# Gated convolution and spatial-gating block with normalised input and output projections

A Trainium2 kernel in Tile, and a series of changes to it. Each change is traced through the code, then its result is given.

The kernel normalises its input, projects it through 24 weight units of seven block products each, and splits the operands of both projections into a high and a low part for the products on TensorE. The unit steps run seven slots each; between the two halves of a slot's products and at the slot's end, `pump` takes convolution and layer-norm items from `fill` as long as the estimate `est["dve"]` stays below `est["pe"]` plus a margin. Nearly all working tiles share tag "u" with `NU` slots, and each slot passes on when its tile's accesses are over. Intermediate results go to DRAM tiles, with most stores held in `outq` until `slot_end` issues them, and come back by loads. An output loop over three column groups then forms the second projection, the residual and the final norm; waits generated from the recorded accesses order the engines.

## The inputs

The reference program's inputs, by name, type and shape:

~~~text
x_prompt: float32 [1, 1024, 1024]
x_sample: float32 [8, 1, 1024]
state_conv: float32 [1, 8, 30, 1024]
norm_g: float32 [1, 1024]
w_in: float32 [1, 1024, 6144]
conv_w: float32 [1, 31, 1024]
conv_b: float32 [1, 1024]
a_ln_g: float32 [1, 1024]
a_ln_b: float32 [1, 1024]
b_ln_g: float32 [1, 1024]
b_ln_b: float32 [1, 1024]
w_s: float32 [1, 8, 128, 128]
b_s: float32 [1, 8, 128]
w_out: float32 [1, 2048, 1024]
final_g: float32 [1024]
~~~

## The kernel

This version passes the check below.

~~~python
from collections import deque
from contextlib import ExitStack
import concourse.bass as bass
import concourse.tile as tile
from concourse import mybir
from concourse._compat import with_exitstack
from concourse.masks import make_identity
F32 = mybir.dt.float32
F32R = mybir.dt.float32r
AF = mybir.ActivationFunctionType
ALU = mybir.AluOpType
D = 1024
NP_ = 1024
NS = 8
NT = NP_ + NS
KT = 8
PW = 258
NG = 3
GWS = (384, 384, 264)
GO = (0, 384, 768)
WDS = ((128, 128, 128), (128, 128, 128), (128, 128, 8))
GS = tuple(slice(o, o + w) for o, w in zip(GO, GWS))
CW = 31
H = CW - 1
EPS = 1e-6
GT = 8
NU = 51
MMT = 0.118
PRODS = (((1, 0), "nB11", "a"), ((1, 1), "nT3", "e"), ((2, 0), "T2", "b"), ((2, 1), "nB21", "a"),
         ((3, 0), "T1", "b"), ((3, 1), "nT4", "c"), ((4, 0), "nB22", "b"))
@with_exitstack
def body(ctx, tc, xT, w_in, w_out, state, stateT, conv_w, vecs, wsT, w00, b_s,
         yT, csT, cs_s, cv_p, cv_s):
    nc = tc.nc
    cpool = ctx.enter_context(tc.tile_pool(name="cpool", bufs=1))
    pool = ctx.enter_context(tc.tile_pool(name="pool", bufs=1))
    psp = ctx.enter_context(tc.tile_pool(name="psp", bufs=1, space=bass.MemoryType.PSUM))
    dpool = ctx.enter_context(tc.tile_pool(name="dpool", bufs=1, space=bass.MemoryType.DRAM))
    def U(shape, name, dt=F32):
        return pool.tile(shape, dt, tag="u", name=name, bufs=NU)
    def PS(tag, name):
        return psp.tile([128, 2, 512], F32, tag="p" + tag, name=name, bufs=1)
    def C(shape, name, dt=F32):
        return cpool.tile(shape, dt, name=name)
    def DR(shape, name):
        return dpool.tile(shape, F32, tag=name, name=name, bufs=1)
    V = nc.vector
    A = nc.scalar
    T = nc.tensor
    G = nc.gpsimd
    SP = nc.sync
    ident = C([128, 128], "ident")
    make_identity(nc, ident)
    ones_m = C([128, 128], "ones_m")
    G.memset(ones_m, 1.0 / D)
    nhalf = C([128, 16], "nhalf")
    G.memset(nhalf, -0.5)
    vec = C([128, 7, 8], "vec")
    cw = C([128, 8, CW], "cw")
    w00t = C([8, 8], "w00t")
    dW = C([8, 8, 8], "dW")
    csmp = C([128, 8, 8], "csmp")
    xrs = C([128, 2, 12], "xrs")
    st6 = C([128, 8, 4, 6], "st6")
    st6s = C([8, 2, 6], "st6s")
    mv = C([128, 9, 2], "mv")
    rs = C([128, 3, 9], "rs")
    CB, AG, AB, BG, BB, NGC, FG = range(7)
    est = {"pe": 0.0, "dve": 0.0}
    def dve(c):
        est["dve"] = max(est["dve"], est["pe"]) + c
    fill = deque()
    outq = deque()
    slotno = [0]
    opened = []
    def later(fn, wait=2):
        outq.append((slotno[0] + wait, fn))
    def pump(margin=1.0, pe_ok=False):
        while fill and est["dve"] < est["pe"] + margin:
            kind, cost, fn = fill[0]
            if kind == "bar":
                if not opened:
                    return
                fill.popleft()
                continue
            if kind == "pe" and not pe_ok:
                return
            fill.popleft()
            fn()
            if kind == "pe":
                est["pe"] += cost
            else:
                dve(cost)
    def slot_end():
        slotno[0] += 1
        while outq and outq[0][0] <= slotno[0]:
            outq.popleft()[1]()
    units = [(n[0], int(n[1])) for n in ("P0 P1 v0 v1 P2 v2 v3 P3 G0 B0 P4 B1 B2 P5 B3 P6 B4 B5 P7 B6 B7 G1 G2 G3"
                                         ).split()]
    mts = {"P": lambda k: (k, 8 + k), "v": lambda j: (32 + 2 * j, 33 + 2 * j), "B": lambda h: (24 + h, 40 + h),
           "G": lambda q: (16 + 2 * q, 17 + 2 * q)}
    N_U = len(units)
    R, HL = {}, {}
    def wload(u, i):
        kind, k = units[u]
        m0, m1 = mts[kind](k)
        half, mt, kh = {1: (0, m0, 0), 2: (1, m0, 1), 3: (1, m1, 1), 4: (1, m1, 0)}[i]
        R[u, i] = U([128, 2, 512], f"R{u}_{i}")
        SP.dma_start(R[u, i][:, half, :], w_in[mt, :, 4 * kh:4 * kh + 4, :].rearrange("p k n -> p (k n)"))
    SUMS = {"S1": ((3, 0), (4, 1), (3, 1)), "S3": ((1, 1), (1, 0), (4, 1)), "S2": ((2, 0), (1, 0), (3, 0)),
            "S4": ((4, 0), (2, 1), (2, 0))}
    def wsum(u, name):
        (oi, oh), (ai, ah), (bi, bh) = SUMS[name]
        V.tensor_tensor(out=R[u, oi][:, oh, :], in0=R[u, ai][:, ah, :], in1=R[u, bi][:, bh, :], op=ALU.add)
        dve(0.62)
    def wsplit(u, i):
        if i == 4:
            t = U([128, 2, 512], f"HL{u}_4", F32R)
            h, l, r = t[:, 0:1, :], t[:, 1:2, :], R[u, 4][:, 0:1, :]
        else:
            h = U([128, 2, 512], f"H{u}_{i}", F32R)
            l = U([128, 2, 512], f"L{u}_{i}", F32R)
            r = R[u, i]
        HL[u, i] = (h, l)
        A.activation(h, r, AF.Copy)
        V.tensor_tensor(out=l, in0=r, in1=h, op=ALU.subtract)
        dve(0.62 if i == 4 else 1.15)
    X = {}
    F = {}
    xr = {}
    def load_x(p, q):
        X[p, q] = U([128, 2, 2, PW], f"x{p}_{q}")
        SP.dma_start(X[p, q].rearrange("p t a c -> p t (a c)"),
                     xT[256 * q:256 * q + 256, 2 * PW * p:2 * PW * (p + 1)].rearrange("(t p) s -> p t s", p=128))
    CH = tuple((128 * i, n) for i, n in enumerate((128, 128, 2)))
    def stat_x(p, q, ps):
        sq = U([128, 2, 2, PW], f"xsq{p}_{q}")
        A.activation(sq, X[p, q], AF.Square)
        for t in range(2):
            for a in range(2):
                for i, (o, n) in enumerate(CH):
                    c = 3 * a + i
                    T.matmul(ps[:n, 0, c:c + 1], lhsT=sq[:, t, a, o:o + n], rhs=ones_m[:, :1],
                             start=(q == 0 and t == 0 and c == 0), stop=(q == 3 and t == 1),
                             skip_group_check=True)
    def rstd_x(p, ps):
        for (n, a) in ((128, 0), (128, 1), (2, 2)):
            V.tensor_scalar(out=xrs[:n, p, a:a + 4:3], in0=ps[:n, 0, a:a + 4:3], scalar1=EPS, scalar2=None, op0=ALU.add)
            G.tensor_tensor(out=xrs[:n, p, 6 + a:6 + a + 4:3], in0=xrs[:n, p, a:a + 4:3], in1=nhalf[:n, :2],
                            op=ALU.pow)
    def bcast_x(p, ps):
        for a in range(2):
            for i, (o, n) in enumerate(CH):
                c = 6 + 3 * a + i
                T.matmul(ps[:, a, o:o + n], lhsT=xrs[:n, p, c:c + 1].to_broadcast([n, 128]), rhs=ident[:n, :n],
                         start=True, stop=True)
        xr[p] = U([128, 2, PW], f"xr{p}")
        A.activation(xr[p], ps[:, :, :PW], AF.Copy)
    def scale_x(p, q):
        for t in range(2):
            V.scalar_tensor_tensor(out=X[p, q][:, t], in0=X[p, q][:, t],
                                   scalar=vec[:, NGC, 2 * q + t:2 * q + t + 1], in1=xr[p], op0=ALU.mult, op1=ALU.mult)
        dve(1.3)
    raw = {}
    def xform(p, name):
        h = U([128, 4, PW], f"h{name}_{p}", F32R)
        l = U([128, 4, PW], f"l{name}_{p}", F32R)
        F[name, p] = (h, l)
        if name in ("nB11", "nB21", "nB22"):
            kh, a = {"nB11": (0, 0), "nB21": (1, 0), "nB22": (1, 1)}[name]
            for j in range(2):
                src = X[p, 2 * kh + j][:, :, a, :]
                hv = h[:, 2 * j:2 * j + 2, :]
                A.activation(hv, src, AF.Copy, scale=-1.0)
                V.scalar_tensor_tensor(out=l[:, 2 * j:2 * j + 2, :], in0=src, scalar=-1.0, in1=hv, op0=ALU.mult,
                                       op1=ALU.subtract)
            dve(1.3)
            return
        t = U([128, 4, PW], f"t{name}_{p}")
        for j in range(2):
            tj = t[:, 2 * j:2 * j + 2, :]
            B11, B12 = (X[p, j][:, :, a, :] for a in range(2))
            B21, B22 = (X[p, 2 + j][:, :, a, :] for a in range(2))
            x0, x1, op = {"nT3": lambda: (B12, B22, ALU.subtract),
                          "T2": lambda: (B11, raw["nT3"][:, 2 * j:2 * j + 2, :], ALU.subtract),
                          "T1": lambda: (B12, B11, ALU.subtract),
                          "nT4": lambda: (B21, raw["T2"][:, 2 * j:2 * j + 2, :], ALU.subtract)}[name]()
            V.tensor_tensor(out=tj, in0=x0, in1=x1, op=op)
        raw[name] = t
        A.activation(h, t, AF.Copy)
        V.tensor_tensor(out=l, in0=t, in1=h, op=ALU.subtract)
        dve(2.4)
    Z = {}
    def prod(i, lanes, kts):
        (wi, wh), name, bank = PRODS[i]
        z = Z[bank]
        for kt in kts:
            cs = slice(kt * 128, kt * 128 + 128)
            for (we, xe) in ((0, 0), (0, 1), (1, 0)):
                for s, (u, p) in enumerate(lanes):
                    first = bank in "ae" and i < 2 and kt == 0 and we == 0 and xe == 0
                    T.matmul(z[:, s, :PW], lhsT=HL[u, wi][we][:, wh, cs], rhs=F[name, p][xe][:, kt, :],
                             start=first, stop=(kt == 3 and we == 1), skip_group_check=True)
                    est["pe"] += MMT
    row = {}
    def spots(lanes, tiles, z, lohi):
        def block(t, s):
            return t[:, s:s + NT].rearrange("q (a b c) -> q a b c", a=2, b=2)
        if lanes[0][0] == lanes[1][0]:
            t, s = tiles[lanes[0][0]]
            return [(slice(0, 2), z[:, :, :PW], block(t, s)[:, :, lohi, :])]
        return [(slice(i, i + 1), z[:, i:i + 1, :PW], block(*tiles[u])[:, p:p + 1, lohi, :])
                for i, (u, p) in enumerate(lanes)]
    FUNC = {"P": AF.Sigmoid, "v": AF.Copy, "B": AF.Silu, "G": AF.Silu}
    def rows(lanes, r):
        for u, p in lanes:
            if (u, r) not in row:
                kind, k = units[u]
                if r == 0 and kind == "P":
                    row[u, r] = (U([128, H + NT], f"apad{k}"), H)
                else:
                    row[u, r] = (U([128, NT], f"row{r}_{u}"), 0)
        return {u: row[u, r] for u, p in lanes}
    def evac0(lanes, z, lohi):
        kind = units[lanes[0][0]][0]
        if kind in "PB":
            r1 = rows(lanes, 1)
            for (sl, src, dst), (_, _, g) in zip(spots(lanes, rows(lanes, 0), z, lohi), spots(lanes, r1, z, lohi)):
                V.scalar_tensor_tensor(out=dst, in0=src, scalar=-1.0, in1=g, op0=ALU.mult, op1=ALU.mult)
            dve(0.66)
            return
        for sl, src, dst in spots(lanes, rows(lanes, 0), z, lohi):
            A.activation(dst, src, FUNC[kind], scale=-1.0)
    def evac1(lanes, z, p7, lohi):
        kind = units[lanes[0][0]][0]
        for sl, src, dst in spots(lanes, rows(lanes, 1), z, lohi):
            V.tensor_tensor(out=dst, in0=src, in1=p7[:, sl, :], op=ALU.add)
            if kind != "v":
                A.activation(dst, dst, FUNC[kind])
        dve(0.62)
    cD = [DR([128, NT], f"cD{k}") for k in range(8)]
    ccD = [DR([128, NT], f"ccD{k}") for k in range(8)]
    sgD = [DR([128, NT], f"sgD{k}") for k in range(8)]
    mbD = [DR([128, NT], f"mbD{k}") for k in range(8)]
    vD = [DR([128, 8, 2, 128], f"vD{j}") for j in range(4)]
    wcD = DR([128, 8, 2, 128], "wcD")
    vsD = DR([8, D], "vsD")
    Ssum = [None]
    cc = {}
    def acc_item(k):
        def acc():
            c = cc.pop(k)
            if k == 0:
                Ssum[0] = U([128, NT], "ssum")
                G.dma_start(Ssum[0], c)
            else:
                G.dma_start(Ssum[0], c, accum_op=ALU.add)
            G.dma_start(cD[k], c)
        fill.append(("dve", 0.0, acc))
    def conv_items(k, ap):
        st = {}
        def start():
            c = U([128, NT], f"c{k}")
            cc[k] = c
            st["c"] = c
            st["b"] = U([128, NP_], f"accb{k}")
            A.activation(c[:, :NP_], ap[:, 0:NP_], AF.Identity, scale=cw[:, k, 0:1],
                         bias=vec[:, CB, k:k + 1])
            A.activation(st["b"], ap[:, 1:1 + NP_], AF.Copy, scale=cw[:, k, 1:2])
            V.scalar_tensor_tensor(out=c[:, NP_:], in0=ap[:, H + NP_:H + NT], scalar=cw[:, k, H:CW],
                                   in1=csmp[:, k, :], op0=ALU.mult, op1=ALU.add)
        fill.append(("dve", 0.15, start))
        def tap(j):
            def f():
                o = st["c"][:, :NP_] if j % 2 == 0 else st["b"]
                V.scalar_tensor_tensor(out=o, in0=ap[:, j:j + NP_], scalar=cw[:, k, j:j + 1],
                                       in1=o, op0=ALU.mult, op1=ALU.add)
            return f
        def gtap(j):
            def f():
                p = U([128, NP_], f"prod{k}_{j}")
                A.activation(p, ap[:, j:j + NP_], AF.Copy, scale=cw[:, k, j:j + 1])
                if j < CW - GT + 2:
                    st["g", j % 2] = p
                else:
                    G.dma_start(st["g", j % 2], p, accum_op=ALU.add)
            return f
        for j in range(2, CW - GT):
            fill.append(("dve", 1.2, tap(j)))
            if j % 2 == 0 and j // 2 <= GT:
                fill.append(("dve", 0.0, gtap(CW - GT + j // 2 - 1)))
            if j == 8 and k:
                acc_item(k - 1)
        def fin():
            c = st["c"]
            V.tensor_tensor(out=c[:, :NP_], in0=c[:, :NP_], in1=st["b"], op=ALU.add)
            for e in range(2):
                G.dma_start(c[:, :NP_], st.pop(("g", e)), accum_op=ALU.add)
        fill.append(("dve", 1.15, fin))
    ln = {}
    lnc = {}
    def ln_items():
        acc_item(7)
        def lnload(k):
            lnc[k] = U([128, NT], f"lc{k}")
            SP.dma_start(lnc[k], cD[k])
        def mean():
            ln["m"] = U([128, NT], "lnmean")
            p = PS("e", "lnm")
            for q in range(2):
                T.matmul(p[:, q, :], lhsT=ones_m, rhs=Ssum[0][:, 512 * q:512 * q + 512], start=True, stop=True)
            A.activation(ln["m"][:, :NP_].rearrange("p (a b) -> p a b", a=2), p, AF.Copy)
            p = PS("e", "lnms")
            T.matmul(p[:, 0, :NS], lhsT=ones_m, rhs=Ssum[0][:, NP_:], start=True, stop=True)
            A.activation(ln["m"][:, NP_:], p[:, 0, :NS], AF.Copy)
            ln["q"] = U([128, NT], "lnq")
            lnload(0)
            lnload(1)
            dve(2.0)
        fill.append(("pe", 2.0, mean))
        def cen(k):
            def f():
                c = lnc[k]
                if k < 6:
                    lnload(k + 2)
                V.tensor_tensor(out=c, in0=c, in1=ln["m"], op=ALU.subtract)
                if k == 0:
                    A.activation(ln["q"], c, AF.Square)
                else:
                    ln["s", k] = U([128, NT], f"lns{k}")
                    A.activation(ln["s", k], c, AF.Square)
                later(lambda: SP.dma_start(ccD[k], lnc.pop(k)), 1)
            return f
        def qacc(k):
            def f():
                V.tensor_tensor(out=ln["q"], in0=ln["q"], in1=ln.pop(("s", k)), op=ALU.add)
            return f
        for k in range(8):
            fill.append(("dve", 1.15, cen(k)))
            if k >= 2:
                fill.append(("dve", 1.15, qacc(k - 1)))
        fill.append(("dve", 1.15, qacc(7)))
        def var():
            p = PS("e", "lnv")
            for c in range(9):
                n = 128 if c < 8 else NS
                T.matmul(p[:n, 0, c:c + 1], lhsT=ln["q"][:, 128 * c:128 * c + n], rhs=ones_m[:, :1],
                         start=True, stop=True)
            V.tensor_scalar(out=rs[:, 0, :8], in0=p[:, 0, :8], scalar1=EPS, scalar2=None, op0=ALU.add)
            V.tensor_scalar(out=rs[:NS, 0, 8:9], in0=p[:NS, 0, 8:9], scalar1=EPS, scalar2=None, op0=ALU.add)
            G.tensor_tensor(out=rs[:, 1, :8], in0=rs[:, 0, :8], in1=nhalf[:, :8], op=ALU.pow)
            G.tensor_tensor(out=rs[:NS, 1, 8:9], in0=rs[:NS, 0, 8:9], in1=nhalf[:NS, :1], op=ALU.pow)
            ln["v"] = True
        fill.append(("pe", 2.0, var))
        fill.append(("bar", 0.0, None))
        fill.append(("pe", 2.5, ln_bc))
        for k in range(8):
            fill.append(("dve", 1.15, lambda k=k: mixa_norm(k)))
            if k:
                fill.append(("dve", 1.6, lambda k=k - 1: mixa_gate(k)))
        fill.append(("dve", 1.6, lambda: mixa_gate(7)))
    def ln_bc():
        ln["r"] = U([128, NT], "lnr")
        p = PS("e", "lnb")
        for c in range(8):
            T.matmul(p[:, c // 4, 128 * (c % 4):128 * (c % 4) + 128], lhsT=rs[:, 1, c:c + 1].to_broadcast([128, 128]),
                     rhs=ident, start=True, stop=True)
        A.activation(ln["r"][:, :NP_].rearrange("p (a b) -> p a b", a=2), p, AF.Copy)
        p = PS("e", "lnbs")
        T.matmul(p[:, 0, :NS], lhsT=rs[:NS, 1, 8:9].to_broadcast([NS, 128]), rhs=ident[:NS, :NS], start=True, stop=True)
        A.activation(ln["r"][:, NP_:], p[:, 0, :NS], AF.Copy)
        for k in range(3):
            mixa_load(k)
    mixa = {}
    def mixa_load(k):
        while outq:
            slot_end()
        mixa[k] = U([128, NT], f"ma{k}")
        SP.dma_start(mixa[k], ccD[k])
        ln["g", k] = U([128, NT], f"sg{k}")
        SP.dma_start(ln["g", k], sgD[k])
    def mixa_norm(k):
        V.tensor_tensor(out=mixa[k], in0=mixa[k], in1=ln["r"], op=ALU.mult)
        A.activation(mixa[k], mixa[k], AF.Silu, scale=vec[:, AG, k:k + 1], bias=vec[:, AB, k:k + 1])
        if k < 5:
            mixa_load(k + 3)
    def mixa_gate(k):
        V.tensor_tensor(out=mixa[k], in0=mixa[k], in1=ln.pop(("g", k)), op=ALU.mult)
        prep_m(0, 0, k)
    vs_ = {}
    def v_work(j, vts):
        va = [U([128, 4, 256], f"va{j}_{q}") for q in range(2)]
        if j == 0:
            vs_["t"] = U([NS, D], "vsm")
        def part(e):
            def f():
                p = PS("e", f"vp{j}_{e}").rearrange("p q (c d) -> p q c d", c=4)
                for c in range(8):
                    T.transpose(p[:, c // 4, c % 4, :], vts[e][:, 128 * c:128 * c + 128], ident)
                for q in range(2):
                    A.activation(va[q][:, :, 128 * e:128 * e + 128], p[:, q], AF.Copy)
                est["pe"] += 0.88
            return f
        def smp():
            p = PS("e", f"vps{j}")
            for e in range(2):
                T.transpose(p[:NS, 0, 128 * e:128 * e + 128], vts[e][:, NP_:], ident)
            A.activation(vs_["t"][:, 256 * j:256 * j + 256], p[:NS, 0, :256], AF.Copy)
            est["pe"] += 0.22
            for c in range(8):
                V.bn_stats(st6[:, c, j, :], va[c // 4][:, c % 4, :])
            dve(8 * 0.35)
            def st():
                SP.dma_start(cv_p[:, 256 * j:256 * j + 256], va[1][:, 3, :])
                for q in range(2):
                    SP.dma_start(vD[j][:, 4 * q:4 * q + 4].rearrange("p c e d -> p c (e d)"), va[q])
            later(st)
            if j == 3:
                v_aggr()
        return [part(0), part(1), smp]
    def v_aggr():
        later(lambda: SP.dma_start(cv_s, vs_["t"]), 0)
        for c in range(8):
            V.bn_aggr(mv[:, c, :], st6[:, c, :, :])
        for q in range(2):
            V.bn_stats(st6s[:, q, :], vs_["t"][:, 512 * q:512 * q + 512])
        V.bn_aggr(mv[:NS, 8, :], st6s)
        dve(4.0)
        for (n, a, b) in ((128, 0, 8), (NS, 8, 9)):
            V.tensor_scalar(out=rs[:n, 0, a:b], in0=mv[:n, a:b, 1], scalar1=EPS, scalar2=None, op0=ALU.add)
            G.tensor_tensor(out=rs[:n, 1, a:b], in0=rs[:n, 0, a:b], in1=nhalf[:n, :b - a], op=ALU.pow)
        for (n, a, b) in ((128, 0, 8), (NS, 8, 9)):
            V.scalar_tensor_tensor(out=rs[:n, 2, a:b], in0=mv[:n, a:b, 0], scalar=-1.0, in1=rs[:n, 1, a:b],
                                   op0=ALU.mult, op1=ALU.mult)
        vs_["n"] = U([NS, D], "vsn")
        A.activation(vs_["n"], vs_["t"], AF.Identity, scale=rs[:NS, 1, 8:9], bias=rs[:NS, 2, 8:9])
        later(lambda: SP.dma_start(vsD, vs_.pop("n")))
    vh, wc = {}, {}
    def v_load(h):
        if h < 8:
            j, e = divmod(h, 2)
            vh[h] = U([128, 8, 128], f"vh{h}")
            SP.dma_start(vh[h], vD[j][:, :, e, :])
            wc[h] = pool.tile([128, 3, 128], F32, tag="wc", name=f"wc{h}", bufs=2)
            SP.dma_start(wc[h][:, 0:2, :], wcD[:, h])
            SP.dma_start(wc[h][:NS, 2, :], vsD[:, 128 * h:128 * h + 128])
    def v_norm(h, cs):
        for c in cs:
            A.activation(vh[h][:, c, :], vh[h][:, c, :], AF.Identity, scale=rs[:, 1, c:c + 1],
                         bias=rs[:, 2, c:c + 1])
    t2 = {}
    def gate_work(h):
        t = U([128, NT], f"t2_{h}")
        t2[h] = t
        def main():
            p = PS("e", f"gp{h}")
            for c in range(8):
                T.matmul(p[:, c // 4, 128 * (c % 4):128 * (c % 4) + 128], lhsT=vh[h][:, c, :], rhs=wc[h][:, 0, :],
                         start=True, stop=True)
            V.scalar_tensor_tensor(
                out=t[:, :NP_].rearrange("p (c d) -> p c d", c=8), in0=p.rearrange("p q (c d) -> p (q c) d", c=4),
                scalar=vec[:, BG, h:h + 1], in1=wc[h][:, 1:2, :].to_broadcast([128, 8, 128]),
                op0=ALU.mult, op1=ALU.add)
            dve(1.2)
            est["pe"] += 1.8
        def smp():
            p = PS("e", f"gs{h}")
            T.matmul(p[:, 0, :NS], lhsT=wc[h][:NS, 2, :], rhs=dW[:, h, :], start=True, stop=True)
            V.scalar_tensor_tensor(
                out=t[:, NP_:], in0=p[:, 0, :NS], scalar=vec[:, BG, h:h + 1],
                in1=wc[h][:, 1, 0:1].to_broadcast([128, NS]), op0=ALU.mult, op1=ALU.add)
            dve(0.15)
            est["pe"] += 0.22
            vh.pop(h)
            wc.pop(h)
        return [main, smp]
    def finish(u):
        kind, k = units[u]
        r0, r1 = row.pop((u, 0))[0], row.pop((u, 1))[0]
        if kind == "P":
            V.memset(r0[:, :H], 0.0)
            later(lambda: SP.dma_start(csT[128 * k:128 * k + 128, :], r0[:, NP_:]), 1)
            conv_items(k, r0)
            if k == 7:
                ln_items()
            return []
        if kind == "v":
            return v_work(k, (r0, r1))
        if kind == "B":
            V.tensor_tensor(out=r0, in0=r0, in1=t2.pop(k), op=ALU.mult)
            dve(1.15)
            later(lambda: SP.dma_start(mbD[k], r0), 1)
            return []
        later(lambda: SP.dma_start(sgD[2 * k], r0), 1)
        later(lambda: SP.dma_start(sgD[2 * k + 1], r1), 1)
        return []
    m_, mr = {}, {}
    yt = {}
    osq = {}
    po = {}
    ow = [(g, half, nt) for g in range(NG) for half in (1, 0) for nt in range(8)]
    wr, wh, wl = {}, {}, {}
    def load_w(s):
        if s < len(ow):
            g, half, nt = ow[s]
            wr[s] = U([128, KT * 128], f"wr{s}")
            SP.dma_start(wr[s], w_out[half, nt].rearrange("p k n -> p (k n)"))
    def split_w(s):
        if s < len(ow):
            r = wr.pop(s)
            wh[s] = U([128, KT * 128], f"wh{s}", F32R)
            A.activation(wh[s], r, AF.Copy)
            wl[s] = U([128, KT * 128], f"wl{s}", F32R)
            V.tensor_tensor(out=wl[s], in0=r, in1=wh[s], op=ALU.subtract)
            dve(1.15)
    def load_m(g, q):
        mr[g, q] = U([128, 2, GWS[g]], f"mr{g}_{q}")
        for e in range(2):
            SP.dma_start(mr[g, q][:, e, :], mbD[2 * q + e][:, GS[g]])
    def prep_m(g, half, kt):
        if kt % 2 == 0:
            h = U([128, 2, GWS[g]], f"mh{g}{half}{kt}", F32R)
            l = U([128, 2, GWS[g]], f"ml{g}{half}{kt}", F32R)
            for e in range(2):
                m_[g, half, kt + e] = (h[:, e, :], l[:, e, :])
            if half:
                src = mr.pop((g, kt // 2))
        elif half:
            return
        if not half:
            h, l = m_[g, half, kt]
            src = mixa[kt][:, GS[g]]
        A.activation(h, src, AF.Copy)
        V.tensor_tensor(out=l, in0=src, in1=h, op=ALU.subtract)
        dve(0.45 * (1 + half))
    def mmo(s, kts):
        g, half, nt = ow[s]
        z = po[g, nt]
        for kt in kts:
            cs = slice(kt * 128, kt * 128 + 128)
            for (w, e) in ((wh[s], 0), (wh[s], 1), (wl[s], 0)):
                T.matmul(z, lhsT=w[:, cs], rhs=m_[g, half, kt][e],
                         start=(half == 1 and kt == 0 and e == 0 and w is wh[s]),
                         stop=(half == 0 and kt == KT - 1 and w is wl[s]), skip_group_check=True)
                est["pe"] += 0.1568
    def load_xr(g):
        for q in range(4):
            yt[g, q] = U([128, 2, GWS[g]], f"yt{g}_{q}")
            SP.dma_start(yt[g, q], xT[256 * q:256 * q + 256, GS[g]].rearrange("(t p) s -> p t s", p=128))
    def evac_o(g, nt):
        y = yt[g, nt // 2][:, nt % 2, :]
        V.tensor_tensor(out=y, in0=po.pop((g, nt)), in1=y, op=ALU.add)
        if nt == 0:
            osq[g] = U([128, 2, GWS[g]], f"osq{g}")
        q = osq[g]
        A.activation(q[:, min(nt, 1), :], y, AF.Square)
        if 0 < nt < 7 + (g < 2):
            V.tensor_tensor(out=q[:, 0, :], in0=q[:, 0, :], in1=q[:, 1, :], op=ALU.add)
        dve(0.9)
    CHS = tuple(tuple((128 * c, n) for c, n in enumerate(w)) for w in WDS)
    def stat_o(g, tag):
        p = PS(tag, f"ov{g}")
        es = (0,) if g < 2 else (0, 1)
        for c, (o, n) in enumerate(CHS[g]):
            for e in es:
                T.matmul(p[:n, 0, c:c + 1], lhsT=osq[g][:, e, o:o + n], rhs=ones_m[:, :1], start=e == 0,
                         stop=e == es[-1])
        for c0, c1, n in ((0, 3, 128),) if g < 2 else ((0, 2, 128), (2, 3, NS)):
            V.tensor_scalar(out=rs[:n, 0, c0:c1], in0=p[:n, 0, c0:c1], scalar1=EPS, scalar2=None, op0=ALU.add)
            G.tensor_tensor(out=rs[:n, 1, c0:c1], in0=rs[:n, 0, c0:c1], in1=nhalf[:n, :c1 - c0], op=ALU.pow)
    def bcast_o(g, tag):
        p = PS(tag, f"ob{g}")
        for c, (o, n) in enumerate(CHS[g]):
            T.matmul(p[:, 0, o:o + n], lhsT=rs[:n, 1, c:c + 1].to_broadcast([n, 128]), rhs=ident[:n, :n],
                     start=True, stop=True)
        po[g, "r"] = p[:, 0, :GWS[g]]
    def norm_o(g, nts):
        for nt in nts:
            y = yt[g, nt // 2][:, nt % 2, :]
            V.scalar_tensor_tensor(out=y, in0=y, scalar=vec[:, FG, nt:nt + 1], in1=po[g, "r"], op0=ALU.mult,
                                   op1=ALU.mult)
            def put(nt=nt, y=y):
                SP.dma_start(yT[128 * nt:128 * nt + 128, GS[g]], y)
            if g < 2:
                oq.append(put)
            else:
                put()
            dve(0.5)
    oq = deque()
    def spatial_a():
        wst = U([128, 8, 128], "wst")
        SP.dma_start(wst, wsT)
        SP.dma_start(w00t, w00.to_broadcast([8, 8]))
        bsb = U([128, 8, 128], "bsb")
        SP.dma_start(bsb, b_s.to_broadcast([128, 8, 128]))
        stt = [U([128, 4, 8, H], f"stt{q}") for q in range(2)]
        for q in range(2):
            SP.dma_start(stt[q], stateT[:, 4 * q:4 * q + 4])
        SP.dma_start(cs_s, state[:, 1:, :])
        return wst, bsb, stt
    def spatial_b(stt):
        for q in range(2):
            ks = slice(4 * q, 4 * q + 4)
            V.tensor_tensor(out=stt[q], in0=stt[q], in1=cw[:, ks, None, :H].to_broadcast([128, 4, 8, H]), op=ALU.mult)
            V.tensor_reduce(out=csmp[:, ks], in_=stt[q], axis=mybir.AxisListType.X, op=ALU.add)
        V.tensor_tensor(out=csmp, in0=csmp, in1=vec[:, CB, :, None].to_broadcast([128, 8, 8]), op=ALU.add)
        V.tensor_tensor(out=dW, in0=ident[:8, None, :8].to_broadcast([8, 8, 8]),
                        in1=w00t[:, :, None].to_broadcast([8, 8, 8]), op=ALU.mult)
        dve(5.0)
    def spatial_c(wst, bsb):
        G.affine_select(out=wst, in_=wst, pattern=[[0, 8], [1, 128]], compare_op=ALU.is_ge, fill=0.0,
                        base=0, channel_multiplier=-1)
        cg = U([128, 8, 128], "cg")
        p = PS("e", "rsum")
        for q in range(2):
            T.matmul(p[:, q, :], lhsT=ones_m, rhs=wst[:, 4 * q:4 * q + 4, :], start=True, stop=True)
        est["pe"] += 1.72
        for h in range(8):
            V.tensor_scalar(out=cg[:, h, :], in0=p[:, h // 4, 128 * (h % 4):128 * (h % 4) + 128],
                            scalar1=vec[:, BB, h:h + 1], scalar2=float(D), op0=ALU.mult, op1=ALU.mult)
        V.tensor_tensor(out=cg, in0=cg, in1=bsb, op=ALU.add)
        dve(3.0)
        def st():
            SP.dma_start(wcD[:, :, 0, :], wst)
            SP.dma_start(wcD[:, :, 1, :], cg)
        later(st)
    steps = [((0, 0), (1, 0)), ((0, 1), (1, 1))] + [((u, 0), (u, 1)) for u in range(2, N_U)]
    with tc.manual_schedule():
        for u in range(2):
            wload(u, 1)
        for q in range(2):
            load_x(0, q)
        SP.dma_start(vec, vecs)
        for q in range(2, 4):
            load_x(0, q)
        for u in range(2):
            wload(u, 4)
        for u in range(2):
            wload(u, 3)
        for q in range(4):
            load_x(1, q)
        for u in range(2):
            wload(u, 2)
        SP.dma_start(cw, conv_w)
        for t in "bc":
            p = PS(t, "warm" + t)
            for s in range(2):
                T.matmul(p[:, s, :PW], lhsT=ones_m, rhs=ident[:, :1].to_broadcast([128, PW]), start=True, stop=True)
        p = PS("e", "xst0")
        for q in range(4):
            stat_x(0, q, p)
        rstd_x(0, p)
        for u in range(2):
            wsum(u, "S3")
            wsplit(u, 1)
            wsum(u, "S1")
        bcast_x(0, PS("e", "xbc0"))
        p1 = PS("a", "xst1")
        scale_x(0, 0)
        scale_x(0, 1)
        xform(0, "nB11")
        scale_x(0, 2)
        scale_x(0, 3)
        xform(0, "nT3")
        def start_x(si, slot):
            if si == 0:
                if slot == 0:
                    xform(0, "T2")
                    for u in range(2):
                        wsum(u, "S2")
                        wsplit(u, 2)
                if slot == 1:
                    xform(0, "nB21")
                if slot == 2:
                    xform(0, "T1")
                    for u in range(2):
                        wsplit(u, 3)
                if slot == 3:
                    xform(0, "nT4")
                    for u in range(2):
                        wsum(u, "S4")
                        wsplit(u, 4)
                if slot == 4:
                    xform(0, "nB22")
                    scale_x(1, 0)
                    scale_x(1, 1)
                if slot == 5:
                    xform(1, "nB11")
                    scale_x(1, 2)
                    scale_x(1, 3)
                if slot == 6:
                    xform(1, "nT3")
            else:
                n = {0: "T2", 1: "nB21", 2: "T1", 3: "nT4", 4: "nB22"}.get(slot)
                if n:
                    xform(1, n)
        nprep = 2
        prev = None
        mixk = [0]
        for si, lanes in enumerate(steps):
            u = lanes[0][0]
            kind, k = units[u]
            work = deque()
            if si == 2:
                est["pe"] = max(est["pe"], est["dve"] - 2.0)
            own = si >= 2
            nxt = u + 1 if si >= 2 else (2 if si == 1 else None)
            if nxt is not None and nxt >= N_U:
                nxt = None
            for slot in range(7):
                (wi, whf), name, bank = PRODS[slot]
                if slot in (0, 1):
                    if si == 0 and slot == 0:
                        for q in range(4):
                            stat_x(1, q, p1)
                        rstd_x(1, p1)
                    Z[bank] = PS(bank, f"z{bank}{si}")
                if own and slot == 0:
                    wsum(u, "S4")
                    wsplit(u, 3)
                if own and slot == 1:
                    wsplit(u, 4)
                if nxt is not None:
                    if slot == 0:
                        wload(nxt, 1)
                    elif slot == 2:
                        wsum(nxt, "S1")
                    elif slot == 3:
                        wsum(nxt, "S3")
                        wload(nxt, 2)
                    elif slot == 4:
                        wsplit(nxt, 1)
                    elif slot == 5:
                        wsum(nxt, "S2")
                    elif slot == 6:
                        wsplit(nxt, 2)
                if slot == 6 and (own or si == 1) or (si == 0 and slot == 6):
                    n2 = 2 if si == 0 else u + 2 if own else 3
                    if n2 < N_U:
                        for i in (4, 3):
                            wload(n2, i)
                prod(slot, lanes, range(0, 2))
                if slot == 0 and prev:
                    pl, zb = prev
                    evac0(pl, zb, 1)
                    if si != 1:
                        for uu in dict.fromkeys(x for x, _ in pl):
                            work.extend(finish(uu))
                if slot == 6 and kind in "PB":
                    evac0(lanes, Z.pop("a"), 0)
                pe_ok = 3 <= slot
                pump(pe_ok=pe_ok)
                prod(slot, lanes, range(2, 4))
                if slot == 0:
                    zb = PS("b", f"zb{si}")
                    A.activation(zb[:, :, :PW], Z["a"][:, :, :PW], AF.Copy)
                    Z["b"] = zb
                    if si == 0:
                        bcast_x(1, PS("e", "xbc1"))
                elif slot == 1:
                    p7 = pool.tile([128, 2, PW], F32, tag="p7", name=f"p7_{si}", bufs=1)
                    A.activation(p7, Z["e"][:, :, :PW], AF.Copy)
                    Z.pop("e")
                elif slot == 2:
                    zc = PS("c", f"zc{si}")
                    A.activation(zc[:, :, :PW], Z["b"][:, :, :PW], AF.Copy)
                    Z["c"] = zc
                elif slot == 3 and kind not in "PB":
                    evac0(lanes, Z.pop("a"), 0)
                elif slot == 4:
                    evac1(lanes, Z["b"], p7, 1)
                elif slot == 5:
                    evac1(lanes, Z.pop("c"), p7, 0)
                elif slot == 6:
                    prev = (lanes, Z.pop("b"))
                for i in range(1, 5):
                    if wi == i and si != 0 and (whf == 1 or i == 4):
                        for uu in dict.fromkeys(x for x, _ in lanes):
                            HL.pop((uu, i))
                if 3 <= slot and work and slot < 6:
                    work.popleft()()
                if si < 2:
                    start_x(si, slot)
                if si == 0 and slot == 5:
                    sp_a = spatial_a()
                if si == 1 and slot == 5:
                    spatial_b(sp_a[2])
                if si == 2 and slot == 3:
                    spatial_c(*sp_a[:2])
                    sp_a = None
                if own and si + 1 < len(steps) and units[u + 1][0] == "B":
                    h = units[u + 1][1]
                    if slot == 2:
                        v_load(h)
                    if slot in (5, 6):
                        v_norm(h, range(4 * (slot - 5), 4 * (slot - 5) + 4))
                if kind == "B" and own:
                    if slot == 1:
                        gw = gate_work(k)
                    if slot in (3, 4):
                        gw.pop(0)()
                if si == len(steps) - 1:
                    if slot == 1:
                        for q in range(4):
                            load_m(0, q)
                    if slot == 2:
                        load_w(0)
                        load_w(1)
                    if slot == 4:
                        prep_m(0, 1, 0)
                        prep_m(0, 1, 2)
                        split_w(0)
                    if slot == 5:
                        prep_m(0, 1, 4)
                        prep_m(0, 1, 6)
                        load_w(2)
                    if slot == 6:
                        split_w(1)
                pump(pe_ok=pe_ok)
                slot_end()
        pl, zb = prev
        evac0(pl, zb, 1)
        finish(N_U - 1)
        while outq:
            slot_end()
        opened.append(True)
        pend = None
        tags = "abce"
        pt = {}
        for s, (g, half, nt) in enumerate(ow):
            if half == 1:
                if nt % 2 == 0:
                    pt[g] = PS(tags[nt // 2], f"po{g}_{nt}")
                po[g, nt] = pt[g][:, nt % 2, :GWS[g]]
            mmo(s, range(0, 2))
            if s:
                wh.pop(s - 1)
                wl.pop(s - 1)
            if pend:
                evac_o(*pend)
                pend = None
            load_w(s + 3)
            split_w(s + 2)
            if half == 0 and nt == 0:
                load_xr(g)
            for _ in range(2):
                if oq:
                    oq.popleft()()
            if half == 0 and nt == 0:
                for kt in range(8):
                    m_.pop((g, 1, kt))
            if half == 1 and nt == 0 and g:
                for kt in range(8):
                    m_.pop((g - 1, 0, kt))
            mmo(s, range(2, 5))
            if half == 1:
                if g > 0 and nt == 1:
                    stat_o(g - 1, "e")
                if g > 0 and nt == 2:
                    bcast_o(g - 1, "e")
                if g > 0 and 3 <= nt < 6:
                    norm_o(g - 1, range(3 * nt - 9, min(3 * nt - 6, 8)))
                if g == 0:
                    pump(1.0 if nt < 5 else 1e9, nt < 6)
                    while outq:
                        slot_end()
                else:
                    prep_m(g, 0, nt)
            elif g < 2:
                if nt == 0:
                    for q in range(4):
                        load_m(g + 1, q)
                elif nt > 1 and nt < 6:
                    prep_m(g + 1, 1, 2 * nt - 4)
            if half == 1 and g == 0:
                pump(1.0, nt < 6)
            mmo(s, range(5, 8))
            if half == 0:
                pend = (g, nt)
        evac_o(*pend)
        stat_o(2, "a")
        bcast_o(2, "b")
        norm_o(2, range(8))
_INS = ["xT", "w_in", "w_out", "state", "stateT", "conv_w", "vecs", "wsT", "w00", "b_s"]
_OUTS = [("yT", (1024, 1032)), ("csT", (1024, 38)), ("cs_s", (8, 29, 1024)), ("cv_p", (128, 1024)),
         ("cv_s", (8, 1024))]
def kernel(x_prompt, x_sample, state_conv, norm_g, w_in, conv_w, conv_b, a_ln_g, a_ln_b, b_ln_g, b_ln_b,
           w_s, b_s, w_out, final_g):
    import numpy as np
    import concourse.bacc as bacc
    from concourse.bass_utils import run_bass_kernel_spmd
    def col(v):
        return np.asarray(v).reshape(8, 128).T
    xp = np.asarray(x_prompt)[0]
    xs = np.asarray(x_sample)[:, 0, :]
    st = np.asarray(state_conv)[0]
    ws = np.asarray(w_s)[0]
    arr = {
        "xT": np.concatenate([xp, xs], axis=0).T,
        "w_in": np.asarray(w_in)[0].reshape(8, 128, 48, 128).transpose(2, 1, 0, 3),
        "w_out": np.asarray(w_out)[0].reshape(2, 8, 128, 8, 128).transpose(0, 3, 2, 1, 4),
        "state": st,
        "stateT": st.transpose(2, 0, 1).reshape(8, 128, 8, 30).transpose(1, 0, 2, 3),
        "conv_w": np.asarray(conv_w)[0].T.reshape(8, 128, 31).transpose(1, 0, 2),
        "vecs": np.stack([col(v) for v in (conv_b, a_ln_g, a_ln_b, b_ln_g, b_ln_b, norm_g, final_g)], axis=1),
        "wsT": ws.transpose(2, 0, 1),
        "w00": ws[:, 0, 0].reshape(1, 8),
        "b_s": np.asarray(b_s).reshape(1, 8, 128),
    }
    arr = {k: np.ascontiguousarray(v) for k, v in arr.items()}
    nc = bacc.Bacc("TRN2", target_bir_lowering=False, num_devices=1, dynamic_dma_scratch_size=1024)
    args = [nc.dram_tensor(n, arr[n].shape, mybir.dt.from_np(arr[n].dtype), kind="ExternalInput").ap() for n in _INS]
    args += [nc.dram_tensor(n, s, F32, kind="ExternalOutput").ap() for n, s in _OUTS]
    with tile.TileContext(nc) as tc:
        body(tc, *args)
    r = run_bass_kernel_spmd(nc, [arr], core_ids=[0]).results[0]
    y = np.ascontiguousarray(r["yT"].T)
    cs = np.ascontiguousarray(r["csT"].T)
    return (y[:1024].reshape(1, 1024, 1024), y[1024:].reshape(8, 1, 1024),
            cs[:30].reshape(1, 1, 30, 1024), np.concatenate([r["cs_s"], cs[30:, None]], axis=1)[None],
            r["cv_p"].reshape(1, 1, 128, 1024), r["cv_s"].reshape(1, 8, 1, 1024))
~~~

## The check

Each version is built for the chip and then run in the instruction-level simulator with its race detector on. The run must end, and the outputs must be finite and agree with the reference within bounds. A version can fail by a data race (a PSUM bank conflict among them), a semaphore race, a deadlock, NaN or inf, wrong values, a read of memory that it has not written, or a refusal by the build. The simulator fills memory that was never written with NaN and refuses most reads of bytes that still belong to an earlier tile. Tile gives a tile its slot at its first write; tiles of one tag take their slots in the order in which the code first writes them, while other ready work may be reordered; a deadlock over slots is found when the kernel is built.

## Change 1, to the kernel above

~~~diff
--- before.py
+++ after.py
@@ -737,7 +737,7 @@
                 if slot == 6 and (own or si == 1) or (si == 0 and slot == 6):
                     n2 = 2 if si == 0 else u + 2 if own else 3
                     if n2 < N_U:
-                        for i in (4, 3):
+                        for i in (4, 3, 1):
                             wload(n2, i)
                 prod(slot, lanes, range(0, 2))
                 if slot == 0 and prev:
~~~

The change adds index 1 to the loop at slot 6, so `wload(n2, 1)` is issued there, while the `wload(nxt, 1)` at slot 0 of the next step stays. Two things are to be checked: whether the 51 slots of tag "u" serve the added tile in first-write order without a deadlock, and whether the `R[u, 1]` tile that `wsum` and `wsplit` use is fully written before they read it.

From `si` 2 on `F` holds 28 tiles. At slot 6, after `wload(n2, 3)`, ten weight tiles are live: four split tiles and three `R` of the next unit, two `R` of unit `n2`, and the current `HL`. In `si` 7 the others are `apad2`, `c1`, `c2`, `accb2`, two `prod`, `ssum`, `vsm`, `vsn`, two `va` and `row1_7`, 12 in all. The added load thus writes tile 28 + 10 + 12 + 1 = 51. Its load is that tile's only access, since slot 0 rebinds the key, so `apad3`, written next, is again the 51st. No first write meets more than 50 tiles with a later access, so each waits only on earlier code and no circle forms.

The tile in use is the one from `wload(nxt, 1)` at slot 0, which fills half 0. At slot 3 `wsum(nxt, "S3")` reads half 0 and `R[u, 4][:, 1, :]` and writes half 1. At slot 4 `wsplit(nxt, 1)` reads both halves. Each read waits on the recorded write, so both halves are complete.

Verdict: it passes the check.

Result: the version passed the check.

## Change 2, on top of change 1

~~~diff
--- before.py
+++ after.py
@@ -24,7 +24,7 @@
 H = CW - 1
 EPS = 1e-6
 GT = 8
-NU = 51
+NU = 50
 MMT = 0.118
 PRODS = (((1, 0), "nB11", "a"), ((1, 1), "nT3", "e"), ((2, 0), "T2", "b"), ((2, 1), "nB21", "a"),
          ((3, 0), "T1", "b"), ((3, 1), "nT4", "c"), ((4, 0), "nB22", "b"))
@@ -373,8 +373,6 @@
             mixa_load(k)
     mixa = {}
     def mixa_load(k):
-        while outq:
-            slot_end()
         mixa[k] = U([128, NT], f"ma{k}")
         SP.dma_start(mixa[k], ccD[k])
         ln["g", k] = U([128, NT], f"sg{k}")
@@ -721,9 +719,7 @@
                 if own and slot == 1:
                     wsplit(u, 4)
                 if nxt is not None:
-                    if slot == 0:
-                        wload(nxt, 1)
-                    elif slot == 2:
+                    if slot == 2:
                         wsum(nxt, "S1")
                     elif slot == 3:
                         wsum(nxt, "S3")
@@ -758,7 +754,7 @@
                     if si == 0:
                         bcast_x(1, PS("e", "xbc1"))
                 elif slot == 1:
-                    p7 = pool.tile([128, 2, PW], F32, tag="p7", name=f"p7_{si}", bufs=1)
+                    p7 = pool.tile([128, 2, PW], F32, tag="p7", name=f"p7_{si}", bufs=2)
                     A.activation(p7, Z["e"][:, :, :PW], AF.Copy)
                     Z.pop("e")
                 elif slot == 2:
~~~

The change sets `NU` to 50, removes the `outq` flush from `mixa_load` and the slot 0 `wload(nxt, 1)`, and gives `p7` two buffers. Two things are to be checked: whether the stores to `ccD[k]` and `sgD[k]` are issued before `mixa_load(k)` reads them, and whether 50 slots of tag "u" serve all tiles in first-write order without a deadlock.

`cen(k)` queues the store to `ccD[k]` with `later(..., 1)`, and only `slot_end` issues it. In the output loop `slot_end` runs only in `while outq:` after a step's first `pump`. `cen(0)` runs at slot 4 of the last unit step. Each output step adds 24 × 0.1568 = 3.76 to `est["pe"]` and 1.15 through `split_w` to `est["dve"]`, and `dve` lifts `est["dve"]` to at least `est["pe"]` before it adds a cost, so one 1.15 item puts it past the margin 1.0 and one is taken per step: `cen(1)`, `cen(2)`, `qacc(1)`, `cen(3)`, `qacc(2)` for `nt` 0 to 4.

At `nt == 5` the margin is `1e9`. One call runs `cen(4)` to `cen(7)`, `var`, `ln_bc`, `mixa_norm(0)` and `mixa_norm(1)`, whose `mixa_load(4)` reads `ccD[4]`. That store still stands in `outq`, so the load has no earlier write to wait on and fetches memory never written. The `sgD` stores left before the output loop.

The 50 slots suffice: where `si` 6 and 7 ask for more in code order, TensorE products or queued SP stores release a tile without waiting on the stalled write. The NaN from `ccD[4]` decides.

Verdict: it produces NaN or inf.

Result: the version produced NaN or inf.

~~~text
NonfiniteError: ccD4_97 has 132096 nan elements, 100%
~~~

## Change 3, on top of change 1

~~~diff
--- before.py
+++ after.py
@@ -24,7 +24,7 @@
 H = CW - 1
 EPS = 1e-6
 GT = 8
-NU = 51
+NU = 50
 MMT = 0.118
 PRODS = (((1, 0), "nB11", "a"), ((1, 1), "nT3", "e"), ((2, 0), "T2", "b"), ((2, 1), "nB21", "a"),
          ((3, 0), "T1", "b"), ((3, 1), "nT4", "c"), ((4, 0), "nB22", "b"))
@@ -721,9 +721,7 @@
                 if own and slot == 1:
                     wsplit(u, 4)
                 if nxt is not None:
-                    if slot == 0:
-                        wload(nxt, 1)
-                    elif slot == 2:
+                    if slot == 2:
                         wsum(nxt, "S1")
                     elif slot == 3:
                         wsum(nxt, "S3")
@@ -758,7 +756,7 @@
                     if si == 0:
                         bcast_x(1, PS("e", "xbc1"))
                 elif slot == 1:
-                    p7 = pool.tile([128, 2, PW], F32, tag="p7", name=f"p7_{si}", bufs=1)
+                    p7 = pool.tile([128, 2, PW], F32, tag="p7", name=f"p7_{si}", bufs=2)
                     A.activation(p7, Z["e"][:, :, :PW], AF.Copy)
                     Z.pop("e")
                 elif slot == 2:
~~~

The change sets `NU` to 50, removes the `wload(nxt, 1)` at slot 0, and gives `p7` two buffers. Two things are to be checked: whether `R[nxt, 1]` is loaded by the slot 6 loop for every unit from the third on before `wsum` and `wsplit` read it, and whether 50 slots of tag "u" serve all tiles in first-write order without a deadlock.

The slot 6 loop has `n2` 2 at `si` 0, 3 at `si` 1 and `u + 2` for `u` 2 to 21, so units 2 to 23 each get `wload(n2, 1)`. It fills half 0. In the next step `wsum(nxt, "S3")` at slot 3 writes half 1 and `wsplit(nxt, 1)` at slot 4 reads both. Units 0 and 1 are loaded before the steps, so every read has its write.

Counting tiles with a later access, `row1_6` at slot 4 of `si` 6 meets 28 of `F`, 9 weights and 13 others, all 50. `H6_3` and `L6_3` end with slot 5's products, which use bank "c" and do not wait on that write. At slot 6 `R8_1` meets 28 + 10 + 12 = 50, and `HL6_4` ends with that slot's products. In `si` 7 `R9_1` meets 50 and takes the slot of `HL7_4`; `apad3` then takes one of `va`, after the SP stores behind `R9_1`. Other first writes meet at most 49. No release waits on the write it serves, so no circle closes.

Verdict: it passes the check.

Result: the version passed the check.

## Change 4, on top of change 1

~~~diff
--- before.py
+++ after.py
@@ -24,7 +24,7 @@
 H = CW - 1
 EPS = 1e-6
 GT = 8
-NU = 51
+NU = 50
 MMT = 0.118
 PRODS = (((1, 0), "nB11", "a"), ((1, 1), "nT3", "e"), ((2, 0), "T2", "b"), ((2, 1), "nB21", "a"),
          ((3, 0), "T1", "b"), ((3, 1), "nT4", "c"), ((4, 0), "nB22", "b"))
@@ -373,8 +373,6 @@
             mixa_load(k)
     mixa = {}
     def mixa_load(k):
-        while outq:
-            slot_end()
         mixa[k] = U([128, NT], f"ma{k}")
         SP.dma_start(mixa[k], ccD[k])
         ln["g", k] = U([128, NT], f"sg{k}")
@@ -642,6 +640,7 @@
         for u in range(2):
             wload(u, 2)
         SP.dma_start(cw, conv_w)
+        sp_a = spatial_a()
         for t in "bc":
             p = PS(t, "warm" + t)
             for s in range(2):
@@ -758,7 +757,7 @@
                     if si == 0:
                         bcast_x(1, PS("e", "xbc1"))
                 elif slot == 1:
-                    p7 = pool.tile([128, 2, PW], F32, tag="p7", name=f"p7_{si}", bufs=1)
+                    p7 = pool.tile([128, 2, PW], F32, tag="p7", name=f"p7_{si}", bufs=2)
                     A.activation(p7, Z["e"][:, :, :PW], AF.Copy)
                     Z.pop("e")
                 elif slot == 2:
@@ -781,11 +780,9 @@
                     work.popleft()()
                 if si < 2:
                     start_x(si, slot)
-                if si == 0 and slot == 5:
-                    sp_a = spatial_a()
-                if si == 1 and slot == 5:
+                if si == 2 and slot == 3:
                     spatial_b(sp_a[2])
-                if si == 2 and slot == 3:
+                if si == 3 and slot == 5:
                     spatial_c(*sp_a[:2])
                     sp_a = None
                 if own and si + 1 < len(steps) and units[u + 1][0] == "B":
~~~

The change sets `NU` to 50, drops the `outq` flush in `mixa_load`, doubles `p7`, calls `spatial_a` before the warm-up matmuls, and moves `spatial_b` and `spatial_c` to later steps. Two things are to be checked: whether 50 slots of tag "u" serve the longer-lived `spatial_a` tiles without a deadlock, and whether `spatial_b` writes `csmp` before any `start` of `conv_items` reads it.

Four `spatial_a` tiles follow 16 others, so start-up stands at 20. The fullest point of the first two steps, equalled by the `l` tile of nB22 at slot 4 of `si` 1, is the `l` tile of T2 at slot 0 of `si` 1: 20 of `F`, one `raw`, 4 `X`, 14 split weights, 4 rows, 4 spatial tiles and 3 `R`, 50 for 50 slots. When `si` 3, still holding `wst` and `bsb`, asks for more in code order, a product or a `wsum` releases a tile without waiting on the stalled write. No circle closes.

`spatial_b` writes `csmp` at slot 3 of `si` 2. `finish(0)` at slot 0 of `si` 2 puts `start`, which reads `csmp[:, k, :]`, at the head of `fill`. The DVE estimate begins that step 2.0 ahead; slot 0 adds 1.77 and 0.66 and loses 2 × 1.416, leaving 1.598. Slot 1 adds 0.62 and loses 1.416, leaving 0.802, below the margin 1.0. So `pump` runs `start` in slot 1, two slots before `csmp` has any write.

The flush dropped from `mixa_load` is a second fault, met only in the output loop.

Verdict: it reads memory that it has not written, or goes out of bounds.

Result: the version read memory that it had not written, or went out of bounds.

~~~text
RuntimeError: Attempt to read data for sbuf tensor csmp_79 (id: 13) accessed memory that's uninitialized
~~~

## Change 5, on top of change 3

~~~diff
--- before.py
+++ after.py
@@ -373,8 +373,6 @@
             mixa_load(k)
     mixa = {}
     def mixa_load(k):
-        while outq:
-            slot_end()
         mixa[k] = U([128, NT], f"ma{k}")
         SP.dma_start(mixa[k], ccD[k])
         ln["g", k] = U([128, NT], f"sg{k}")
@@ -642,6 +640,7 @@
         for u in range(2):
             wload(u, 2)
         SP.dma_start(cw, conv_w)
+        sp_a = spatial_a()
         for t in "bc":
             p = PS(t, "warm" + t)
             for s in range(2):
@@ -779,11 +778,9 @@
                     work.popleft()()
                 if si < 2:
                     start_x(si, slot)
-                if si == 0 and slot == 5:
-                    sp_a = spatial_a()
-                if si == 1 and slot == 5:
+                if si == 2 and slot == 3:
                     spatial_b(sp_a[2])
-                if si == 2 and slot == 3:
+                if si == 3 and slot == 5:
                     spatial_c(*sp_a[:2])
                     sp_a = None
                 if own and si + 1 < len(steps) and units[u + 1][0] == "B":
~~~

The change removes the `outq` flush from `mixa_load`, calls `spatial_a` before the warm-up matmuls, and moves `spatial_b` and `spatial_c` to later steps. Two things are to be checked: whether `csmp` is written by `spatial_b` before the first `start` of `conv_items` that `pump` runs, and whether each store to `ccD[k]` and `sgD[k]` is issued before `mixa_load(k)` reads it.

`csmp` gets its values from the `tensor_reduce` and the bias add in `spatial_b`, now at slot 3 of `si` 2. `finish(0)` queues `conv_items(0)` at slot 0 of that step, and its `start` reads `csmp[:, k, :]`. At `si == 2` the DVE estimate stands 2.0 ahead of PE. Slot 0 charges 0.62, 1.15 and 0.66 against two halves of 1.416, leaving 1.598, so its pumps take nothing. Slot 1 charges 0.62 against one half: 0.802, under the margin 1.0. `pump` then runs `start`, and its `scalar_tensor_tensor` reads `csmp` two slots before the first write; no earlier write exists to wait on.

The stores hold no better. `cen(7)` only queues its store, and the `pump` with margin `1e9` at `nt == 5` runs `cen(7)`, `ln_bc` and `mixa_norm(4)`, which calls `mixa_load(7)`, with no `slot_end` between. `ccD[7]` is thus loaded before its store is issued, a second fault. It lies in the output loop, after all unit steps, so the read of unwritten `csmp` in the third step is met first.

Verdict: it reads memory that it has not written, or goes out of bounds.

Result: the version read memory that it had not written, or went out of bounds.

~~~text
RuntimeError: Attempt to read data for sbuf tensor csmp_79 (id: 13) accessed memory that's uninitialized
~~~
